# A change to a kernel

A Trainium2 kernel in raw Bass. Each change is traced through the code before it is run; then its result is given, and at the end why.

## The inputs

From the reference program:

~~~python
D_MODEL = 1024
BATCH = 1
SEQ = 256
DEPTH = 2
GRID_W = 64
CTX_LEN = 256
EPS = 1e-6
M_HEADS = 4
M_DH = D_MODEL // M_HEADS
M_WIDTH = M_HEADS * M_DH
M_CHUNK = 128
A_HEADS = 8
A_DH = D_MODEL // (2 * A_HEADS)
A_WIDTH = A_HEADS * 2 * A_DH
Q_BLOCK = 128
ROPE_BASE = 10000.0
H_WIDTH = D_MODEL
H_EMB = 33
H_FFN = 64
H_DECAY_MIN_PCT = 0.3
H_DECAY_MAX_PCT = 1.5
SHORT_CONV = 3
N_EXPERTS = 32
N_GROUPS = 4
TOPK_GROUPS = 1
TOP_K = 2
D_EXPERT = 512
MOE_BLOCK = 128
IN_SPLITS = (M_WIDTH, M_WIDTH, M_WIDTH, M_WIDTH, 4 * M_HEADS,
             A_WIDTH, A_WIDTH, A_WIDTH,
             H_WIDTH, H_WIDTH, H_WIDTH,
             3 * D_MODEL)
D_IN = sum(IN_SPLITS)
kernel_name = 'hybrid_mlstm_diffattn_hyena_moe_dit'
~~~

The reference program's inputs, by name, type and shape:

~~~text
x: float32 [1, 256, 1024]
c: float32 [1, 1024]
ctx: float32 [1, 256, 1024]
c_ctx: float32 [1024]
mod_w: float32 [2, 1024, 6144]
mod_b: float32 [2, 6144]
norm1_g: float32 [2, 1024]
norm2_g: float32 [2, 1024]
w_in: float32 [2, 1024, 13328]
merge_b: float32 [2, 3072]
m_conv_w: float32 [2, 3, 2048]
m_conv_b: float32 [2, 2048]
m_gate_b: float32 [2, 16]
m_norm_g: float32 [2, 256]
a_qnorm_g: float32 [2, 64]
a_knorm_g: float32 [2, 64]
a_lambda: float32 [2, 4, 64]
a_subln_g: float32 [2, 128]
h_conv_w: float32 [2, 3, 3072]
h_conv_b: float32 [2, 3072]
h_ffn_w1: float32 [2, 33, 64]
h_ffn_b1: float32 [2, 64]
h_ffn_w2: float32 [2, 64, 64]
h_ffn_b2: float32 [2, 64]
h_ffn_w3: float32 [2, 64, 2048]
h_freq: float32 [2, 64]
h_decay: float32 [2, 2048]
h_bias: float32 [2, 1024]
w_br_m: float32 [2, 1024, 1024]
w_br_a: float32 [2, 1024, 1024]
w_br_h: float32 [2, 1024, 1024]
w_out: float32 [2, 1024, 1024]
router_w: float32 [1024, 32]
router_b: float32 [32]
e_w1: float32 [2, 32, 1024, 512]
e_w3: float32 [2, 32, 1024, 512]
e_w2: float32 [2, 32, 512, 1024]
~~~

## The kernel

This version passes the check below. Parts that the changes do not touch are left out, as marked.

~~~python
import math
from contextlib import ExitStack, contextmanager
import numpy as np
import concourse.bass as bass
from concourse import mybir
P = 128
D = 1024
KC = D // P
SEQ = 256
NTOK = 2 * SEQ
DEPTH = 2
EPS = 1e-6
M_HEADS, M_DH = 4, 256
A_HEADS, A_DH = 8, 64
N_EXP, N_GRP, D_EXP, TOP_K = 32, 4, 512, 2
# ... lines 16 to 18 left out
SLOT = 128
# ... lines 20 to 35 left out
N_COLS = 217
# ... lines 37 to 60 left out
class Ahead:
    def __init__(self, nc, name):
        self.rounded, self.split, self.done = (nc.alloc_semaphore(f"{name}_{what}") for what in ("rounded", "split", "done"))
# ... lines 64 to 100 left out
        last = pe.matmul(out, lhs(k), rhs(k), start=(k == 0), stop=(k == n - 1))
# ... lines 102 to 107 left out
def remainder(v, lo, raw, hi):
    return v.tensor_tensor(lo, raw, hi.bitcast(F32), ALU.subtract)
def split_accumulate(pe, out, lhs, rhs, n, before=None):
# ... lines 111 to 116 left out
        last = pe.matmul(out, l_hi, r_lo, start=False, stop=(k == n - 1))
# ... lines 118 to 143 left out
def gate_products(pe, K, l, branch, ahead, s, ks):
# ... lines 145 to 148 left out
    w_hi, w_lo = gate_weights(K, branch, s)
# ... lines 150 to 152 left out
        last = pe.matmul(out, w_hi[:, k, :], K.Hlo[:, k, t0:], start=False, stop=(k == KC - 1))
# ... lines 154 to 208 left out
def stage_norm_filter(nc, K, l):
# ... lines 210 to 213 left out
    with stage(nc, *names) as (consts_in, late_consts_in, ones_set, tanh_done, silu_done, modulated, rows_copied, mod_turned, mod_step, layer_done, sin_in, sin_done,
# ... lines 215 to 238 left out
        rows = K.f(166, 512)
        two_pi_lo = 2 * math.pi - two_pi_hi
        K.mix_ahead = following = Ahead(nc, f"hyena{l}")
# ... lines 242 to 525 left out
def stage_hyena(nc, K, l):
    t0, ns = spans(l)
    nt = ns * SEQ
    names = ("tile_in0", "tile_in1", "tile_used", "projected", "centred", "convolved", "z_ready", "z_turned",
             "z_copied", "analysed", "mixed", "synthesised", "descaled", "unit_out", "chain", "w_rounded", "w_split", "cond_in", "cond_tanh", "cond_ready", "mod_in0", "mod_in1", "modulated")
    with stage(nc, *names) as (tile_in0, tile_in1, tile_used, projected, centred, convolved, z_ready, z_turned,
# ... lines 532 to 537 left out
        K.merge_ahead = ahead = Ahead(nc, f"merge{l}2")
        granules_ahead = K.mix_ahead
        raw = [K.ring(s).rearrange("p (j k c) -> p j k c", j=3, k=KC) for s in range(2)]
        W = [[halves(K, 124 + 24 * s + 8 * j, 128 + 24 * s + 8 * j, KC * P, KC) for j in range(3)] for s in range(2)]
# ... lines 542 to 593 left out
        def _(pe):
            def project(u, s, j, before=None):
# ... lines 596 to 598 left out
                w_hi, w_lo = W[s][j]
# ... lines 600 to 708 left out
        def _(v):
# ... lines 710 to 752 left out
            def modulate(n):
                v.wait_ge(mod_in[n % 2], n // 2 * 16 + 16)
                w = next_mod_tile(K, n)[0].rearrange("p (c n) -> p c n", c=2)
                for c in range(2):
                    v.scalar_tensor_tensor(out=w[:, c, :], in0=w[:, c, :], scalar=0.5, in1=cond, op0=ALU.mult, op1=ALU.mult,
                                           accum_out=K.mod[:, G1 + 2 * (3 * KC + n) + c, 1:2]).then_inc(modulated, 1)
# ... lines 759 to 800 left out
def stage_merge(nc, K, l, branch, first):
    t0, ns = spans(l)
    nt = ns * SEQ
    order = {2: 0, 1: 1, 0: 2}[branch]
    with stage(nc, "tile_in0", "tile_in1", "cond_in", "cond_tanh", "cond_ready", "mod_in0", "mod_in1", "modulated", "mod_step", "first_rounded", "gate_split", "w_rounded", "w_split", "y_rounded", "y_split", "projected", "tanh_done", "gated",
# ... lines 806 to 811 left out
        K.mix_ahead = following = Ahead(nc, f"mix{l}{branch}")
# ... lines 813 to 817 left out
        GW = [gate_weights(K, branch, s) for s in range(2)]
        VW = [value_weights(K, branch, s) for s in range(2)]
        presplit = branch != 1
        y_hi, y_lo = halves(K, *{2: (164, 180), 1: (132, 148), 0: (128, 144)}[branch], KC * NTOK, KC)
        th = [K.f((104 if branch else 194) + 2 * s, nt) for s in range(2)]
        bank = lambda s, j: gate_bank(branch, s) + j
# ... lines 824 to 859 left out
        def _(pe):
            pe.sem_inc(merged, 2)
            def unit(u, s, gated_ahead=False):
                pe.wait_ge(w_split, u + 1)
                if not gated_ahead:
                    pe.wait_ge(merged, u + 1)
                    w_hi, w_lo = GW[s]
# ... lines 867 to 944 left out
        def _(v):
# ... lines 946 to 966 left out
            def modulate(u, s):
# ... lines 968 to 970 left out
                for c in range(2):
                    for i, st in enumerate(streams):
                        products = w[:, c, :] if i else K.ps[:, 4 + 2 * c:6 + 2 * c, :].rearrange("p b n -> p (b n)")
                        v.scalar_tensor_tensor(out=products, in0=w[:, c, :], scalar=0.5, in1=cond[:, i, :], op0=ALU.mult, op1=ALU.mult,
                                               accum_out=K.mod[:, G1 + 2 * (mod_from + u) + c, st:st + 1]).then_inc(modulated, 1)
# ... lines 976 to 1025 left out
def stage_out(nc, K, l):
    t0, ns = spans(l)
    nt = ns * SEQ
    with stage(nc, "tile_in0", "tile_in1", "projected", "added", "squared", "summed", "w_rounded", "w_split", "y_rounded",
               "y_split") as (tile_in0, tile_in1, projected, added, squared, summed, w_rounded, w_split, y_rounded,
# ... lines 1031 to 1034 left out
        W = [halves(K, 168, 176, KC * 256, KC), halves(K, 88, 96, KC * 256, KC)]
        weights_of = lambda u: W[u % 2] if u else first_out(K)
        y_hi, y_lo = halves(K, 48, 152, KC * NTOK, KC)
# ... lines 1038 to 1050 left out
        def _(pe):
            pe.sem_inc(added, 4 * ns)
            for u in range(KC // 2):
                s = u % 2
                w_hi, w_lo = weights_of(u)
# ... lines 1056 to 1116 left out
def stage_attention(nc, K, l):
    t0, ns = spans(l)
    nt = ns * SEQ
# ... lines 1120 to 1126 left out
    with stage(nc, *names) as (consts_in, tile_in0, tile_in1, lam_step, lam_sum, q_projected, k_projected, v_projected,
# ... lines 1128 to 1132 left out
        K.merge_ahead = ahead = Ahead(nc, f"merge{l}1")
        values_ahead = K.mix_ahead
        W = [halves(K, 160 + 8 * j, 164 + 8 * j, KC * P, KC) for j in range(3)]
# ... lines 1136 to 1169 left out
        def _(pe):
# ... lines 1171 to 1178 left out
            def products(j, t, ks, ahead_of=None):
                w_hi, w_lo = ahead_of or W[(1, 2, 0)[j]]
# ... lines 1181 to 1460 left out
def stage_mlstm(nc, K, l):
    t0, ns = spans(l)
    nt = ns * SEQ
# ... lines 1464 to 1469 left out
    with stage(nc, *names) as (raw_in0, raw_in1, w_rounded, w_split, qk_projected, centred, tapped, tanhed, qk_ready, v_projected,
# ... lines 1471 to 1485 left out
        W = [K.f(109 + 8 * i, 4 * NTOK).rearrange("p (b t) -> p b t", b=4) for i in range(2)]
        den = K.f(125, 16)
        K.merge_ahead = ahead = Ahead(nc, f"merge{l}0")
# ... lines 1489 to 1496 left out
        junk = K.f(126, 256)
# ... lines 1498 to 1500 left out
        parts = [(b, t0 if b < 2 else SEQ) for b in range(4)]
# ... lines 1502 to 1526 left out
        def _(pe):
# ... lines 1528 to 1545 left out
            def project_qk(h):
                for j in range(4):
# ... lines 1548 to 1553 left out
                    w_hi, w_lo = granule(h, j)
# ... lines 1555 to 1569 left out
            def project_o(h):
                for c in range(2):
                    w_hi, w_lo = granule(h, 6 + c)
# ... lines 1573 to 1736 left out
        def _(v):
# ... lines 1738 to 1747 left out
            def gate_scans():
                v.wait_ge(gates_ahead.done, 1)
                v.tensor_scalar(g, K.ps[:, GATE_BANK, :], K.cols[:, l, C_GB:C_GB + 1], None, ALU.add).then_inc(biased, 1)
# ... lines 1751 to 1906 left out
def stage_moe(nc, K, l):
    t0, ns = spans(l)
    nt = ns * SEQ
    T = nt // P
    A = TOP_K * nt
    SC = A // P
    S = SLOT // 2
    HF = D_EXP // 2
# ... lines 1915 to 1923 left out
    with stage(nc, *names) as (rooted, scaled, normed, v_normed, h_split, slots_ready, rows_made, rows_copied, diags, w_ready, pt_ready, y_rounded, y_split, consts_in, logits, logits_copied, logits_turned, exped, routed, counted, h_turned,
# ... lines 1925 to 1929 left out
        direct = ns == 1
        slot_at, over_at, place_of = (K.f(88 + 0.25 * i, n) for i, n in enumerate((N_EXP, 16, 1)))
# ... lines 1932 to 1934 left out
        xg = [K.f(16 + 2 * s, KC * S).rearrange("p (k t) -> p k t", k=KC) for s in range(2)]
        th = [K.f(20 + s, HF) for s in range(2)]
        part, g = K.f(22, HF), K.f(23, HF)
# ... lines 1938 to 1941 left out
        dest = K.route[:, 0:2 * T].rearrange("p (t j) -> p t j", j=2)
        wsel = K.route[:, 8:8 + 2 * T].rearrange("p (t j) -> p t j", j=2)
# ... lines 1944 to 2013 left out
        def lower_one(pe, k, s, fs=range(4)):
            for f in fs:
                for h in range(2):
                    last = pe.matmul(lowered(k)[h * S:h * S + S, :], gT[s][:, f % 2, f // 2, :], w2[s][:, f, h * 512:h * 512 + 512],
# ... lines 2018 to 2023 left out
        def tanh_one(act, k, s):
            act.wait_ge(half_up, k + 1)
            act.activation(th[s], raised(0), ACT.Tanh, scale=0.5).then_inc(tanh_done, 1)
        def copy_turned(act, k, s):
            act.wait_ge(g_turned, k + 1)
            act.activation(gT[s], raised(0).rearrange("p (j h t) -> p j h t", j=2, h=2), ACT.Copy).then_inc(g_copied, 1)
        def gate_half(v, k, s):
            v.wait_ge(tanh_done, k + 1)
            v.scalar_tensor_tensor(out=part, in0=th[s], scalar=1.0, in1=raised(0), op0=ALU.add,
                                   op1=ALU.mult).then_inc(gate_step, 1)
        def gate_whole(v, k):
            v.wait_ge(up, k + 1)
# ... lines 2036 to 2041 stand in the diff
            return last
        def keep(v, s, r):
            return v.tensor_copy(ys[:, :, bass.ds(r, S)].rearrange("p (h m) t -> p m h t", h=2),
                                 K.ps[:, 4 * s + 3, :].rearrange("p (m h t) -> p m h t", m=4, h=2))
        with nc.Block() as block:
# ... lines 2047 to 2051 left out
            h_hi, h_lo = (K.r(kib, T * D).rearrange("p (t d) -> p t d", t=T) for kib in (68 + 4 * T, 68))
# ... lines 2053 to 2057 left out
            place = lambda n: (n % T, slice(n // T * 512, n // T * 512 + 512))
# ... lines 2059 to 2099 left out
            def _(pe):
# ... lines 2101 to 2124 left out
                for m, n in enumerate(early_turns):
                    turn(n)
                    if ns == 2 and m == 0:
                        pe.wait_ge(logits_copied, 1)
                        pe.transpose(K.ps[:, 3, P:2 * P], logit_rows, K.ident).then_inc(logits_turned, 1)
# ... lines 2130 to 2136 left out
                for j in range(T):
                    last = pe.matmul(within[:, j + 1:T + 1, :], K.ones, both[:, j:j + 1, :].to_broadcast([P, T - j, 32]),
                                     start=False, stop=(j == T - 1))
                last.then_inc(counted, 1)
                def gather(n):
                    d, c = n % KC, n // KC
                    if n == 0:
                        pe.wait_ge(h_split, T)
                    if n == 4:
                        pe.wait_ge(h_split, 2 * T)
                    if n >= 4:
                        pe.wait_ge(gathered, n - 3)
                    for q in range(2 * T):
                        if d == 0 and q % 2 == 0:
                            pe.wait_ge(onehot, c * T + q // 2 + 1)
                        last = pe.matmul(K.ps[:, 4 + n % 4, :], (h_hi, h_lo)[q % 2][:, q // 2, d * P:d * P + P],
                                         oh[:, q // 2, c * 512:c * 512 + 512], start=(q == 0), stop=(q == 2 * T - 1))
                    last.then_inc(sorted_, 1)
# ... lines 2155 to 2163 left out
                if direct:
                    gather_early()
                    pe.wait_ge(early_copied, 2)
                    raise_both(pe, 0, 0)
                    for n in range(4):
                        gather(n)
# ... lines 2170 to 2175 stand in the diff
                    for n in range(n_first):
                        gather(n)
                pe.wait_ge(starts_ready, 1)
                for m, j in enumerate((0, 1, 4, 5) if EXTRAS else (0, 1)):
                    last = pe.transpose(K.ps[0:1, starts_bank, m * P:m * P + P], eb[:, j:j + 1], K.ident)
# ... lines 2181 to 2186 stand in the diff
            def _(act):
                act.activation(rstd, total, ACT.Ln, scale=1.0 / D, bias=K.eps).then_inc(rooted, 1)
                act.wait_ge(rooted, 1)
# ... lines 2190 to 2198 left out
                def rounded(ns_):
                    for m in ns_:
                        act.wait_ge(h_turned, m + 1)
                        i, d = place(turns[m])
                        act.activation(h_hi[:, i, d], turn_bank(turns[m]), ACT.Copy).then_inc(h_copied, 1)
                rounded(range(2))
                act.wait_ge(logits, 1)
                if ns == 2:
                    act.activation(logit_rows, K.ps[:, 3, 0:P], ACT.Copy).then_inc(logits_copied, 1)
# ... lines 2208 to 2213 left out
                if direct:
                    act.preload_act_table(ACT.Exp)
                    both_xg = K.f(16, 2 * KC * S).rearrange("p (s k t) -> p k s t", s=2, k=KC)
                    for m in range(2):
                        act.wait_ge(early_made, m + 1)
                        act.activation(both_xg[:, 4 * m:4 * m + 4], K.ps[:, 2 + m, :].rearrange("p (k s t) -> p k s t", k=4, s=2),
                                       ACT.Copy).then_inc(early_copied, 1)
                    tanh_one(act, 0, 0)
                for n in range(KC * A // 512):
                    d, c = n % KC, n // KC
# ... lines 2224 to 2229 stand in the diff
            @block.vector
            def _(v):
                ch = Chain(v, chain)
# ... lines 2233 to 2244 left out
                def rest(n):
                    v.wait_ge(h_copied, turns.index(n) + 1)
                    i, d = place(n)
                    remainder(v, h_lo[:, i, d], turn_bank(n), h_hi[:, i, d]).then_inc(h_split, 1)
# ... lines 2249 to 2292 left out
                if direct:
                    within = counts[:, 0:T * 32].rearrange("p (t e) -> p t e", e=32)[:, :, 0:2]
                    do(v.scalar_tensor_tensor(out=early_rank, in0=within, scalar=1.0, in1=both[:, :, 0:2], op0=ALU.add, op1=ALU.mult))
                    v.tensor_tensor(early_oh.rearrange("p t (s n) -> p t s n", s=2),
                                    slot_iota[:, 1:S + 1].rearrange("p (a b n) -> p a b n", a=1, b=1).to_broadcast([P, T, 2, S]),
                                    early_rank.rearrange("p t (s a) -> p t s a", a=1).to_broadcast([P, T, 2, S]),
                                    ALU.is_equal).then_inc(early_marked, 1)
# ... lines 2300 to 2321 left out
                for c in range(A // 512):
                    at = slice(c * 512, c * 512 + 512)
                    for i in range(T):
                        do(v.tensor_scalar(oh[:, i, at], slot_iota[:, at], dest[:, i, 0:1], None, ALU.is_equal))
                        v.scalar_tensor_tensor(out=oh[:, i, at], in0=slot_iota[:, at], scalar=dest[:, i, 1:2], in1=oh[:, i, at].bitcast(F32),
                                               op0=ALU.is_equal, op1=ALU.add).then_inc(onehot, 1)
# ... lines 2328 to 2395 left out
                else:
                    do(v.tensor_copy(ints[:, START:START + 32], start[0:1, :]))
                    for i, j in enumerate((1, 4)):
                        do(v.tensor_scalar(over_rows[:, 16 * i:16 * i + 16], K.ident[:, 0:16], eb[:, j:j + 1], None, ALU.mult))
                v.sem_inc(starts_ready, 1)
                if direct:
                    gate_half(v, 0, 0)
                    gate_whole(v, 0)
                    do(v.tensor_scalar(place_of, K.pidx, S - 0.5, -float(S), ALU.is_gt, ALU.mult))
                    do(v.tensor_tensor(place_of, place_of, K.pidx, ALU.add))
                    own_slots(slot_at, start, cum, ALU.is_lt)
# ... lines 2407 to 2411 left out
                for j, o in enumerate((first, second)):
                    do(v.tensor_tensor(prod, o, s_, ALU.mult))
                    do(v.tensor_reduce(wsel[:, :, j:j + 1], prod, AX.X, ALU.add))
                do(v.tensor_tensor(wsum.rearrange("p (t a) -> p t a", a=1), wsel[:, :, 0:1], wsel[:, :, 1:2], ALU.add))
# ... lines 2416 to 2421 stand in the diff
                v.wait_ge(starts_turned, 1)
                do(v.tensor_copy(ints[:, OVER_E:OVER_E + 16], K.ps[0:1, starts_bank, 0:16]))
                do(v.tensor_copy(ints[:, OVER_S:OVER_S + 16], K.ps[0:1, starts_bank, P:P + 16]))
                if EXTRAS:
                    do(v.tensor_copy(ints[:, EXPERT:EXPERT + BLOCKS], K.ps[0:1, 0, 2 * P:2 * P + BLOCKS]))
                    do(v.tensor_copy(ints[:, START:START + BLOCKS], K.ps[0:1, 0, 3 * P:3 * P + BLOCKS]))
# ... lines 2428 to 2446 stand in the diff
                number = lambda eng: eng.value_load(ints[0:1, OVER_N:OVER_N + 1], min_val=0, max_val=n_over)
                @block.sync
                def _(sp):
                    refill = lambda *a: refill_direct(sp, *a)
                    refill_direct(sp, 1, 1, parts=(2,))
                    with sp.Fori(0, (FIRST - 2 - OPEN) // 2) as i:
                        for s in range(2):
                            refill(i * 2 + (s + OPEN), s)
# ... lines 2455 to 2459 left out
                    with sp.Fori(0, over_steps) as i:
                        with sp.If(n > i * OVER_STEP):
                            for b in (i * OVER_STEP + j for j in range(OVER_STEP)):
                                e = sp.value_load(ints[0:1, bass.ds(b + OVER_E, 1)], min_val=0, max_val=N_EXP - 1)
# ... lines 2464 to 2475 left out
                def _(pe):
                    def combine(s, begin=False, end=False):
                        for m in range(4):
                            for n, y in enumerate((y_hi[s], y_lo[s])):
                                for h in range(2):
                                    half = slice(h * S, h * S + S)
# ... lines 2482 to 2502 stand in the diff
                        combine(1 - s).then_inc(combined, 1)
                        turn_one(pe, k)
                        lower_whole(pe, k, s)
                    def finish(k, s, end=False):
                        pe.wait_ge(y_split, k + 1)
                        combine(s, end=end).then_inc(combined, 1)
                    turn_one(pe, 1)
                    lower_whole(pe, 1, 1)
                    for s in range(2):
                        expert(OPEN + s, s, first=s == 0)
                    with pe.Fori(0, (FIRST - 2 - OPEN) // 2) as i:
                        for s in range(2):
                            expert(i * 2 + (s + 2 + OPEN), s)
# ... lines 2516 to 2551 left out
                def _(act):
                    def weighed(k, s):
                        act.wait_ge(down_done, k + 1)
                        act.wait_ge(pt_ready, k + 1)
                        if not (isinstance(k, int) and k < 2):
# ... lines 2557 to 2569 stand in the diff
                    for s in range(2):
                        expert(OPEN + s, s, first=s == 0)
                    with act.Fori(0, (FIRST - 2 - OPEN) // 2) as i:
                        for s in range(2):
                            expert(i * 2 + (s + 2 + OPEN), s)
                    n = number(act)
                    act.wait_ge(combined, FIRST)
                    with act.Fori(0, over_steps) as i:
                        with act.If(n > i * OVER_STEP):
                            for b in (i * OVER_STEP + j for j in range(OVER_STEP)):
# ... lines 2580 to 2583 left out
                                act.activation(gT[0], raised(0).rearrange("p (j h t) -> p j h t", j=2, h=2), ACT.Copy).then_inc(o_copied, 1)
                                act.wait_ge(o_down, b + 2)
                                act.wait_ge(o_placed, b + 1)
                                act.wait_ge(o_combined, b + 1)
                                act.activation(y_hi[0], lowered(b), ACT.Copy, scale=w_slot[0]).then_inc(o_rounded, 1)
                    act.wait_ge(o_combined, n + 1)
                    for m in range(LAST):
                        expert(FIRST + m, m % 2)
                @block.vector
                def _(v):
# ... lines 2594 to 2630 stand in the diff
                                               op0=ALU.mult, op1=ALU.subtract).then_inc(y_split, 1)
                    def expert(k, s, then=True, alone=False):
# ... lines 2633 to 2639 stand in the diff
                        v.wait_ge(g_turned, k + 1)
                    v.sem_inc(taken, 2)
# ... lines 2642 to 2655 stand in the diff
                    with v.Fori(0, (FIRST - 4 - OPEN) // 2) as i:
                        for s in range(2):
                            expert(i * 2 + (s + 2 + OPEN), s)
                    for k in range(FIRST - 2, FIRST):
                        expert(k, k % 2, then=False)
                    split(FIRST - 1, 1)
                    v.wait_ge(combined, FIRST)
# ... lines 2663 to 2665 left out
                    with v.Fori(0, over_steps) as i:
                        with v.If(n > i * OVER_STEP):
                            for b in (i * OVER_STEP + j for j in range(OVER_STEP)):
                                r = v.value_load(ints[0:1, bass.ds(b + OVER_S, 1)], min_val=0, max_val=A)
                                slot = over_at[:, bass.ds(b, 1)]
# ... lines 2671 to 2677 stand in the diff
                                v.wait_ge(o_step, b + 2)
                                v.wait_ge(o_up, b + 2)
                                v.scalar_tensor_tensor(out=g, in0=part, scalar=0.5, in1=raised(1), op0=ALU.mult,
# ... lines 2681 to 2687 stand in the diff
                    for m in range(2):
                        take(FIRST + m, m)
                    v.wait_ge(o_combined, n + 1)
                    for m in range(LAST):
                        expert(FIRST + m, m % 2, then=m < LAST - 2, alone=m == 0)
                    split(N_EXP - 1, 1)
                    v.wait_ge(combined, N_EXP)
                    for d in range(KC):
                        v.scalar_tensor_tensor(out=K.X[:, d, SEQ:], in0=total_of(d), scalar=K.mod[:, 48 * l + G2 + d, 1:2],
# ... lines 2697 to 2699 left out
        tiled = lambda a: a.rearrange("p (t n) -> p t n", t=T)
        d_dest, w_hi, w_lo = ([tiled(K.r(kib + 2 * j, nt)) for j in range(2)] for kib in (32, 36, 40))
        w_raw = [tiled(K.f(44 + 2 * j, nt)) for j in range(2)]
        rows = K.f(48, 4 * nt).rearrange("p (r t) -> p r t", r=4)
        junk = [K.f(56 + 4 * n, 2 * nt) for n in range(2)]
        slot_of, w_slot = (K.f(64 + 0.25 * n, SC) for n in range(2))
        with nc.Block() as block:
            number = lambda eng: eng.value_load(ints[0:1, OVER_N:OVER_N + 1], min_val=0, max_val=n_over)
            @block.sync
            def _(sp):
                def refill(p, s, k, block, freed=None):
                    e = sp.value_load(ints[0:1, bass.ds(block + EXPERT, 1)], min_val=0, max_val=N_EXP - 1) if EXTRAS else p + 2
                    for i, sem in enumerate((half_up, up, down_done)):
# ... lines 2713 to 2746 left out
            def _(pe):
# ... lines 2748 to 2752 left out
                def row(r):
                    parts = [(hi, None) for hi in (d_dest[r],)] if r < 2 else [(w_hi[r - 2], w_lo[r - 2])]
                    out = K.ps[:, (2, 6, 2, 6)[r], 0:nt]
                    pe.wait_ge(diags, (2, 2, 8, 8)[r])
                    if r >= 2:
                        pe.wait_ge(rows_copied, r - 1)
                    for hi, lo in parts:
                        last = pe.matmul(out, K.ones_r, hi.rearrange("p t n -> p (t n)"), start=True, stop=lo is None)
                        if lo is not None:
                            last = pe.matmul(out, K.ones_r, lo.rearrange("p t n -> p (t n)"), start=False, stop=True)
                    last.then_inc(rows_made, 1)
                def expert(k, s, p=None, first=False, rows=False, after_extra=False):
# ... lines 2765 to 2773 left out
                    if rows:
                        pe.wait_ge(rows_copied, 4)
# ... lines 2776 to 2798 left out
                with pe.Fori(0, over_steps) as i:
                    with pe.If(n > i * OVER_STEP):
                        for b in (i * OVER_STEP + j for j in range(OVER_STEP)):
# ... lines 2802 to 2812 left out
                            pe.wait_ge(o_stored, b + 1)
                            turn_back(pe, 0).then_inc(o_back, 1)
                pe.wait_ge(o_stored, n + 1)
                last_blocks()
            @block.scalar
            def _(act):
                act.preload_act_table(ACT.Exp)
                def expert(e, s, with_rows=False):
                    act.wait_ge(half_up, e + 1)
                    act.activation(th[s], K.ps[:, 4 * s, 0:HF], ACT.Tanh, scale=0.5).then_inc(tanh_done, 1)
                    if with_rows:
                        for r in range(4):
                            act.wait_ge(rows_made, r + 1)
                            act.activation(rows[:, r, :], K.ps[:, (2, 6, 2, 6)[r], 0:nt], ACT.Copy).then_inc(rows_copied, 1)
                    act.wait_ge(g_turned, e + 1)
                    act.activation(gT[s], gated_turned(s), ACT.Copy).then_inc(g_copied, 1)
                    act.wait_ge(down_done, e + 1)
                    act.activation(y[s], K.ps[:, 4 * s + 2, :], ACT.Copy).then_inc(y_out, 1)
# ... lines 2831 to 2837 left out
                with act.Fori(0, over_steps) as i:
                    with act.If(n > i * OVER_STEP):
                        for b in (i * OVER_STEP + j for j in range(OVER_STEP)):
                            act.wait_ge(o_half, b + 2)
                            act.wait_ge(o_step, b + 1)
                            act.activation(th[0], K.ps[:, 0, 0:HF], ACT.Tanh, scale=0.5).then_inc(o_tanh, 1)
                            act.wait_ge(o_turned, b + 1)
                            act.activation(gT[0], gated_turned(0), ACT.Copy).then_inc(o_copied, 1)
                            act.wait_ge(o_down, b + 2)
                            act.wait_ge(o_back, b + 1)
                            act.activation(y[0], K.ps[:, 2, :], ACT.Copy).then_inc(o_out, 1)
# ... lines 2849 to 2852 left out
            def _(v):
                def take(e, s):
                    r = v.value_load(ints[0:1, bass.ds(e + START, 1)], min_val=0, max_val=A)
                    v.tensor_copy(xg[s], xs[:, :, bass.ds(r, S)]).then_inc(taken, 1)
# ... lines 2857 to 2861 left out
                def diagonals():
                    v.wait_ge(taken, BLOCKS)
                    for c in range(SC):
                        v.tensor_scalar(slot_of[:, c:c + 1], K.pidx, float(c * P), None, ALU.add).then_inc(slots_ready, 1)
                    spread = lambda out, cols: v.tensor_tensor(out, K.ident.rearrange("p (a n) -> p a n", a=1).to_broadcast([P, T, P]),
                                                               cols.to_broadcast([P, T, P]), ALU.mult)
                    for j in range(2):
                        spread(d_dest[j], dest[:, :, j:j + 1]).then_inc(diags, 1)
                    for j in range(2):
                        spread(w_raw[j], wsel[:, :, j:j + 1]).then_inc(diags, 1)
                        spread(w_hi[j], wsel[:, :, j:j + 1]).then_inc(diags, 1)
                    v.wait_ge(diags, 6)
                    for j in range(2):
                        remainder(v, w_lo[j], w_raw[j], w_hi[j]).then_inc(diags, 1)
                def weigh(cs):
                    v.wait_ge(slots_ready, SC)
                    v.wait_ge(rows_copied, 4)
                    for c in cs:
                        if c >= 2:
                            v.wait_ge(w_ready, c - 1)
                        v.scalar_tensor_tensor(out=junk[c % 2], in0=rows[:, 0:2, :].rearrange("p r t -> p (r t)"), scalar=slot_of[:, c:c + 1],
                                               in1=rows[:, 2:4, :].rearrange("p r t -> p (r t)"), op0=ALU.is_equal, op1=ALU.mult,
                                               accum_out=w_slot[:, c:c + 1]).then_inc(w_ready, 1)
# ... lines 2885 to 2912 left out
                def last_blocks(extra):
# ... lines 2914 to 2916 left out
                    v.wait_ge(o_stored, extra + 1)
# ... lines 2918 to 2925 left out
                    v.wait_ge(w_ready, SC)
# ... lines 2927 to 2931 left out
                v.sem_inc(o_stored, 1)
                v.sem_inc(o_back, 1)
                with v.Fori(0, over_steps) as i:
                    with v.If(n > i * OVER_STEP):
                        for b in (i * OVER_STEP + j for j in range(OVER_STEP)):
                            r = v.value_load(ints[0:1, bass.ds(b + OVER_S, 1)], min_val=0, max_val=A)
                            v.wait_ge(o_up, b + 1)
                            v.tensor_copy(xg[0], xs[:, :, bass.ds(r, S)]).then_inc(o_taken, 1)
# ... lines 2940 to 2947 left out
                            v.wait_ge(o_stored, b + 1)
                            keep(v, 0, r).then_inc(o_stored, 1)
                last_blocks(n)
                v.wait_ge(stored, BLOCKS + 2)
        with nc.Block() as block:
            y_hi, y_lo = (K.r(kib, SC * D).rearrange("p (c d) -> p c d", c=SC) for kib in (104, 136))
            pt = K.r(32, SC * nt).rearrange("p (c t) -> p c t", c=SC)
# ... lines 2955 to 2961 left out
            def _(v):
                def place(c):
                    v.tensor_scalar(pt[:, c, :], rows[:, 0, :], slot_of[:, c:c + 1], None, ALU.is_equal).then_inc(combine_step, 1)
                    v.wait_ge(combine_step, c + 1)
                    v.scalar_tensor_tensor(out=pt[:, c, :], in0=rows[:, 1, :], scalar=slot_of[:, c:c + 1], in1=pt[:, c, :].bitcast(F32),
                                           op0=ALU.is_equal, op1=ALU.add).then_inc(pt_ready, 1)
                for c in range(SC):
                    place(c)
                    for n in (2 * c, 2 * c + 1):
                        at = slice(n % 2 * 512, n % 2 * 512 + 512)
                        v.wait_ge(y_rounded, n + 1)
                        v.scalar_tensor_tensor(out=y_lo[:, c, at], in0=K.ps[:, n % 2, :], scalar=w_slot[:, c:c + 1], in1=y_hi[:, c, at].bitcast(F32),
                                               op0=ALU.mult, op1=ALU.subtract).then_inc(y_split, 1)
# ... lines 2975 to 3016 left out
def build(nc, A):
    K = Core(A)
    LEFT.clear()
    with ExitStack() as ctx:
        sb = lambda n, s, d=F32: ctx.enter_context(nc.sbuf_tensor(n, s, d))
# ... lines 3022 to 3024 left out
        def place(kib, n):
            at = int(kib * 256)
            assert at + n <= CUT * 256 or at >= CUT * 256, (kib, n)
            return low[:, at:at + n] if at < CUT * 256 else high[:, at - CUT * 256:at - CUT * 256 + n]
# ... lines 3029 to 3032 left out
        K.f, K.r = place, rounded_at
        K.i = lambda kib, n: place(kib, n).bitcast(I32)
        K.ring = lambda s, n=3072: place(64 + 12 * s, n)
        chunked = lambda kib: K.f(kib, KC * NTOK).rearrange("p (k t) -> p k t", k=KC)
        K.X, K.H, K.Y, K.YB = chunked(0), chunked(16), chunked(32), chunked(48)
        K.dft = K.f(172, 4 * 2 * SEQ).rearrange("p (c t n) -> p c t n", c=4, t=2)
        K.spec = K.f(180, 2 * 2 * D).rearrange("p (c f n) -> p c f n", c=2, f=2)
        K.neg_m = K.f(132, 8 * NTOK).rearrange("p (r t) -> p r t", r=8)
        K.gate_cols = K.f(148, 2 * 4 * 36).rearrange("p (j t r) -> p j t r", j=2, t=4)
        K.masks = K.f(150, 2 * 2 * SEQ).rearrange("p (d b t) -> p d b t", d=2, b=2)
        K.hs = K.f(154, 4 * D).rearrange("p (t h c) -> p t h c", t=4, h=M_HEADS)
        K.og = K.YB
        K.Hhi, K.Hlo = (K.r(kib, KC * NTOK).rearrange("p (k t) -> p k t", k=KC) for kib in (16, 88))
        ident = sb("ident", [P, P]); K.ident = ident[:, :]
        ones = sb("ones", [P, P]); K.ones = ones[:, :]
        ones_r = sb("ones_rounded", [P, P], F32R); K.ones_r = ones_r[:, :]
        group64 = sb("group64", [P, P]); K.group64 = group64[:, :]
        rot = sb("rot", [P, P]); K.rot = rot[:, :]
        before = sb("before", [P, P]); K.before = before[:, :]
        iota = sb("iota", [P, 32]); K.iota = iota[:, :]
        cols = sb("cols", [P, DEPTH * N_COLS]); K.cols = cols[:, :].rearrange("p (l n) -> p l n", l=DEPTH)
# ... lines 3054 to 3063 left out
        ps = ctx.enter_context(nc.psum_tensor("ps", [P, 8, 512], F32))
        K.ps = ps[:, :, :]
        K.early = Early(nc, 4)
        K.first = Transfers(nc, "first_in", 13)
# ... lines 3068 to 3116 left out
def lay_out(inp):
# ... lines 3118 to 3128 left out
    cols = np.zeros((DEPTH, P, N_COLS), f)
# ... lines 3130 to 3146 left out
        for row, src in ((0, 0), (32, 8), (64, 4), (96, 12)):
# ... lines 3148 to 3190 left out
~~~

## The check

Each version is built for the chip and then run in the instruction-level simulator with its race detector on. The run must end, and the outputs must be finite and agree with the reference within bounds. A version can fail by a data race, a semaphore race, a deadlock, NaN or inf, wrong values, a read of memory that it has not written, or a refusal by the build. The simulator fills memory that was never written with NaN and refuses most reads of bytes that still belong to an earlier tile.

## Change 1, to the kernel above

~~~diff
--- before.py
+++ after.py
@@ -2036,6 +2036,57 @@
             v.wait_ge(gate_step, k + 1)
             v.scalar_tensor_tensor(out=g, in0=part, scalar=0.5, in1=raised(1), op0=ALU.mult,
                                    op1=ALU.mult).then_inc(gated, 1)
+        if direct:
+            xg = [K.f(16 + 2 * s, KC * S).rearrange("p (k t) -> p k t", k=KC) for s in range(2)]
+            y_hi, y_lo = ([K.r(kib + 2 * s, 512) for s in range(2)] for kib in (26, 62))
+            pt = [K.r(66 + s, nt) for s in range(2)]
+            rows = K.f(100, 4 * nt).rearrange("p (r t) -> p r t", r=4)
+            junk = K.f(30, 2 * nt)
+            w_slot = [K.f(61 + 0.25 * s, 1) for s in range(2)]
+            tiled = lambda a: a.rearrange("p (t n) -> p t n", t=T)
+            d_dest, w_hi, w_lo = ([tiled(K.r(kib + j, nt)) for j in range(2)] for kib in (92, 94, 96))
+            w_raw = [tiled(K.f(98 + j, nt)) for j in range(2)]
+            total_of = lambda j: K.ps[:, 4 + j // 2, j % 2 * SEQ:j % 2 * SEQ + SEQ]
+            row_bank = lambda r: K.ps[:, r % 2, HF:HF + nt]
+        def row(pe, r):
+            pe.wait_ge(diags, 2 if r < 2 else 8)
+            if r >= 2:
+                pe.wait_ge(rows_copied, r - 1)
+            parts = [d_dest[r]] if r < 2 else [w_hi[r - 2], w_lo[r - 2]]
+            for n, piece in enumerate(parts):
+                last = pe.matmul(row_bank(r), K.ones_r, piece.rearrange("p t n -> p (t n)"), start=(n == 0), stop=(n == len(parts) - 1))
+            last.then_inc(rows_made, 1)
+        def diagonals(v):
+            spread = lambda out, cols: v.tensor_tensor(out, K.ident.rearrange("p (a n) -> p a n", a=1).to_broadcast([P, T, P]),
+                                                       cols.to_broadcast([P, T, P]), ALU.mult)
+            for j in range(2):
+                spread(d_dest[j], dest[:, :, j:j + 1]).then_inc(diags, 1)
+            for j in range(2):
+                spread(w_raw[j], wsel[:, :, j:j + 1]).then_inc(diags, 1)
+                spread(w_hi[j], wsel[:, :, j:j + 1]).then_inc(diags, 1)
+            v.wait_ge(diags, 6)
+            for j in range(2):
+                remainder(v, w_lo[j], w_raw[j], w_hi[j]).then_inc(diags, 1)
+        def weigh(v, s, slot):
+            v.scalar_tensor_tensor(out=junk, in0=rows[:, 0:2, :].rearrange("p r t -> p (r t)"), scalar=slot,
+                                   in1=rows[:, 2:4, :].rearrange("p r t -> p (r t)"), op0=ALU.is_equal, op1=ALU.mult,
+                                   accum_out=w_slot[s])
+            return v.tensor_scalar(pt[s], rows[:, 0, :], slot, None, ALU.is_equal)
+        def mark(v, s, slot):
+            return v.scalar_tensor_tensor(out=pt[s], in0=rows[:, 1, :], scalar=slot, in1=pt[s].bitcast(F32),
+                                          op0=ALU.is_equal, op1=ALU.add)
+        def seat(v, k, s):
+            slot = slot_at[:, bass.ds(k, 1)]
+            if not (isinstance(k, int) and k < 2):
+                v.wait_ge(combined, k - 1)
+                v.wait_ge(y_split, k)
+            else:
+                v.wait_ge(rows_copied, 4)
+            if not (isinstance(k, int) and k == 0):
+                v.wait_ge(pt_ready, k)
+            weigh(v, s, slot).then_inc(w_ready, 1)
+            v.wait_ge(w_ready, k + 1)
+            mark(v, s, slot).then_inc(pt_ready, 1)
         def turn_back(pe, s):
             for m in range(4):
                 last = pe.transpose(K.ps[:, 4 * s + 3, m * P:m * P + P], y[s][:, m * P:m * P + P], K.ident)
@@ -2170,6 +2221,8 @@
                     turn_one(pe, 0)
                     lower_whole(pe, 0, 0)
                     raise_both(pe, 1, 1)
+                    row(pe, 0)
+                    row(pe, 1)
                     n_first = 4
                 else:
                     n_first = KC * A // 512 * 3 // 4
@@ -2181,6 +2234,9 @@
                 if direct:
                     last = pe.matmul(limits, K.ones, over_rows, start=True, stop=True)
                 last.then_inc(starts_turned, 1)
+                if direct:
+                    row(pe, 2)
+                    row(pe, 3)
                 for n in range(n_first, KC * A // 512):
                     gather(n)
             @block.scalar
@@ -2224,6 +2280,9 @@
                     if direct and n == 4:
                         copy_turned(act, 0, 0)
                         tanh_one(act, 1, 1)
+                        for r in range(4):
+                            act.wait_ge(rows_made, r + 1)
+                            act.activation(rows[:, r, :], row_bank(r), ACT.Copy).then_inc(rows_copied, 1)
                     act.wait_ge(sorted_, n + 1)
                     act.activation(xs[:, d, c * 512:c * 512 + 512], K.ps[:, 4 + n % 4, :], ACT.Copy).then_inc(gathered, 1)
                 act.wait_ge(gathered, KC * A // 512)
@@ -2416,6 +2475,7 @@
                 do(v.reciprocal(wsum, wsum))
                 do(v.tensor_tensor(wsel, wsel, wsum.rearrange("p (t a) -> p t a", a=1).to_broadcast([P, T, 2]), ALU.mult))
                 if direct:
+                    diagonals(v)
                     v.wait_ge(g_turned, 1)
                     gate_half(v, 1, 1)
                     gate_whole(v, 1)
@@ -2428,19 +2488,10 @@
                 if direct:
                     do(v.tensor_copy(over_limits, limits))
                     own_slots(over_at, over_limits[:, 0:16], over_limits[:, 16:32], ALU.is_ge)
+                    for k in range(2):
+                        seat(v, k, k)
                 v.wait_ge(onehot, T * A // 512)
         if direct:
-            xg = [K.f(16 + 2 * s, KC * S).rearrange("p (k t) -> p k t", k=KC) for s in range(2)]
-            y_hi, y_lo = ([K.r(kib + 2 * s, 512) for s in range(2)] for kib in (26, 62))
-            pt = [K.r(66 + s, nt) for s in range(2)]
-            rows = K.f(68, 4 * nt).rearrange("p (r t) -> p r t", r=4)
-            junk = K.f(72, 2 * nt)
-            w_slot = [K.f(74 + 0.25 * s, 1) for s in range(2)]
-            tiled = lambda a: a.rearrange("p (t n) -> p t n", t=T)
-            d_dest, w_hi, w_lo = ([tiled(K.r(kib + j, nt)) for j in range(2)] for kib in (76, 78, 80))
-            w_raw = [tiled(K.f(82 + j, nt)) for j in range(2)]
-            total_of = lambda j: K.ps[:, 4 + j // 2, j % 2 * SEQ:j % 2 * SEQ + SEQ]
-            row_bank = lambda r: K.ps[:, 6 + r % 2, 0:nt]
             LAST, OPEN = 8, 2
             FIRST = N_EXP - LAST
             with nc.Block() as block:
@@ -2482,21 +2533,10 @@
                                     last = pe.matmul(total_of(4 * h + m), y[half, m * P:m * P + P], pt[s][half, :],
                                                      start=(begin and m % 2 == 0 and n == 0), stop=(end and m % 2 == 1 and n == 1))
                         return last
-                    def row(r):
-                        pe.wait_ge(diags, 2 if r < 2 else 8)
-                        if r >= 2:
-                            pe.wait_ge(rows_copied, r - 1)
-                        parts = [d_dest[r]] if r < 2 else [w_hi[r - 2], w_lo[r - 2]]
-                        for n, part in enumerate(parts):
-                            last = pe.matmul(row_bank(r), K.ones_r, part.rearrange("p t n -> p (t n)"), start=(n == 0), stop=(n == len(parts) - 1))
-                        last.then_inc(rows_made, 1)
                     def expert(k, s, first=False):
                         pe.wait_ge(taken, k + 1)
                         raise_both(pe, k, s)
                         if first:
-                            for r in range(4):
-                                row(r)
-                            pe.wait_ge(rows_copied, 4)
                             pe.wait_ge(y_split, 1)
                             combine(0, begin=True).then_inc(combined, 1)
                         pe.wait_ge(y_split, k)
@@ -2557,13 +2597,10 @@
                             act.wait_ge(combined, k - 1)
                         act.activation(y_hi[s], lowered(k), ACT.Copy, scale=w_slot[s]).then_inc(y_rounded, 1)
                     def expert(k, s, first=False):
-                        tanh_one(act, k, s)
                         if first:
-                            for r in range(4):
-                                act.wait_ge(rows_made, r + 1)
-                                act.activation(rows[:, r, :], row_bank(r), ACT.Copy).then_inc(rows_copied, 1)
                             for m in range(2):
                                 weighed(m, m)
+                        tanh_one(act, k, s)
                         copy_turned(act, k, s)
                         weighed(k, s)
                     copy_turned(act, 1, 1)
@@ -2594,37 +2631,6 @@
                     def take(k, s):
                         r = v.value_load(ints[0:1, bass.ds(k + START, 1)], min_val=0, max_val=A)
                         v.tensor_copy(xg[s], xs[:, :, bass.ds(r, S)]).then_inc(taken, 1)
-                    def diagonals():
-                        spread = lambda out, cols: v.tensor_tensor(out, K.ident.rearrange("p (a n) -> p a n", a=1).to_broadcast([P, T, P]),
-                                                                   cols.to_broadcast([P, T, P]), ALU.mult)
-                        for j in range(2):
-                            spread(d_dest[j], dest[:, :, j:j + 1]).then_inc(diags, 1)
-                        for j in range(2):
-                            spread(w_raw[j], wsel[:, :, j:j + 1]).then_inc(diags, 1)
-                            spread(w_hi[j], wsel[:, :, j:j + 1]).then_inc(diags, 1)
-                        v.wait_ge(diags, 6)
-                        for j in range(2):
-                            remainder(v, w_lo[j], w_raw[j], w_hi[j]).then_inc(diags, 1)
-                    def weigh(s, slot):
-                        v.scalar_tensor_tensor(out=junk, in0=rows[:, 0:2, :].rearrange("p r t -> p (r t)"), scalar=slot,
-                                               in1=rows[:, 2:4, :].rearrange("p r t -> p (r t)"), op0=ALU.is_equal, op1=ALU.mult,
-                                               accum_out=w_slot[s])
-                        return v.tensor_scalar(pt[s], rows[:, 0, :], slot, None, ALU.is_equal)
-                    def mark(s, slot):
-                        return v.scalar_tensor_tensor(out=pt[s], in0=rows[:, 1, :], scalar=slot, in1=pt[s].bitcast(F32),
-                                                      op0=ALU.is_equal, op1=ALU.add)
-                    def place(k, s):
-                        slot = slot_at[:, bass.ds(k, 1)]
-                        if not (isinstance(k, int) and k < 2):
-                            v.wait_ge(combined, k - 1)
-                            v.wait_ge(y_split, k)
-                        else:
-                            v.wait_ge(rows_copied, 4)
-                        if not (isinstance(k, int) and k == 0):
-                            v.wait_ge(pt_ready, k)
-                        weigh(s, slot).then_inc(w_ready, 1)
-                        v.wait_ge(w_ready, k + 1)
-                        mark(s, slot).then_inc(pt_ready, 1)
                     def split(k, s):
                         v.wait_ge(y_rounded, k + 1)
                         v.scalar_tensor_tensor(out=y_lo[s], in0=lowered(k), scalar=w_slot[s], in1=y_hi[s].bitcast(F32),
@@ -2633,7 +2639,7 @@
                         if not alone:
                             split(k - 1, 1 - s)
                         gate_half(v, k, s)
-                        place(k, s)
+                        seat(v, k, s)
                         gate_whole(v, k)
                         if then:
                             take(k + 2, s)
@@ -2642,14 +2648,12 @@
                     for k in range(2):
                         v.wait_ge(up, k + 1)
                         take(OPEN + k, k)
-                    diagonals()
                     v.wait_ge(g_turned, 2)
+                    split(0, 0)
+                    split(1, 1)
                     gate_half(v, OPEN, 0)
                     gate_whole(v, OPEN)
-                    for k in range(2):
-                        place(k, k)
-                        split(k, k)
-                    place(OPEN, 0)
+                    seat(v, OPEN, 0)
                     take(OPEN + 2, 0)
                     v.wait_ge(g_turned, OPEN + 1)
                     expert(OPEN + 1, 1)
@@ -2671,7 +2675,7 @@
                                 v.wait_ge(o_up, b + 1)
                                 v.tensor_copy(xg[0], xs[:, :, bass.ds(r, S)]).then_inc(o_taken, 1)
                                 v.wait_ge(o_combined, b + 1)
-                                weigh(0, slot).then_inc(o_placed, 1)
+                                weigh(v, 0, slot).then_inc(o_placed, 1)
                                 v.wait_ge(o_tanh, b + 1)
                                 v.scalar_tensor_tensor(out=part, in0=th[0], scalar=1.0, in1=raised(0), op0=ALU.add,
                                                        op1=ALU.mult).then_inc(o_step, 1)
@@ -2681,7 +2685,7 @@
                                                        op1=ALU.mult).then_inc(o_gated, 1)
                                 v.wait_ge(o_placed, b + 1)
                                 v.wait_ge(o_rounded, b + 1)
-                                mark(0, slot).then_inc(o_stored, 1)
+                                mark(v, 0, slot).then_inc(o_stored, 1)
                                 v.wait_ge(o_stored, b + 1)
                                 v.scalar_tensor_tensor(out=y_lo[0], in0=lowered(b), scalar=w_slot[0], in1=y_hi[0].bitcast(F32),
                                                        op0=ALU.mult, op1=ALU.subtract).then_inc(o_split, 1)
~~~

### Trace

1. Hunks in order.
- (a) The `direct` names move ahead of the first block. `rows` goes from 68 to 100 KiB, `junk` 72 to 30, `w_slot` 74 to 61, `d_dest/w_hi/w_lo/w_raw` 76..83 to 92..99. `row_bank` goes from banks 6/7, columns 0:256, to banks 0/1, columns 256:512. `row`, `diagonals`, `weigh`, `mark` and `seat` (formerly `place`) become outer functions.
- (b) PE, first block: `row(pe, 0)`, `row(pe, 1)` after `raise_both(pe, 1, 1)`.
- (c) PE: rows 2 and 3 after `starts_turned`, before gathers 4..7.
- (d) ACT at `n == 4`: four row copies after `tanh_one(act, 1, 1)`.
- (e) DVE: `diagonals(v)` after `wsel` is scaled.
- (f) DVE: `seat` for k=0,1 after `own_slots(over_at, ...)`.
- (g) Second block: PE loses the rows and a `rows_copied` wait; ACT puts `weighed(0)`, `weighed(1)` before `tanh_one(2)`; DVE splits 0 and 1 before `gate_half(2)`, then `seat(2)`. The overflow calls gain an argument.

2. Sizes with `direct`: ns=1, nt=256, T=2, A=512, S=64, HF=256. `rows` is 4*256*4 = 4 KiB, 100..104. `junk` is 2 KiB, 30..32, above `y_hi` at 26..30. `d_dest` to `w_raw` take 1 KiB each, 92..100. `w_slot` takes 4 bytes per partition at 61 and 61.25. `pt` is 66..68, just under `h_lo` at 68..76; `h_hi` is 76..84. The old addresses 68..83 would have hit live `h_lo/h_hi` during gathers, and the new ones do not. `slot_at`, `over_at` and `place_of` begin at 88, 88.25 and 88.5. The places of `xs`, `oh`, `eb`, `over_rows` and the weights are left out, so their overlap with 92..104 or 61 cannot be tested here.

3. Is `wsel` complete when `diagonals` reads it? The producer is `do(v.tensor_tensor(wsel, wsel, ...))`. The operand of `do` is already emitted when `do` runs, so its wait can only follow the instruction. This matches the `oh` code, where a plain instruction directly reads what the preceding `do` wrote. `w_raw` and `w_hi` reach their consumer through `v.wait_ge(diags, 6)`: two `d_dest` plus four spreads. The two remainders bring it to 8, which is the PE's wait for rows 2 and 3.

4. Can the first block deadlock? DVE increments `starts_ready`, gates expert 0, then runs `diagonals` without an outside wait. PE gathers 0..3, turns 0, lowers 0, raises 1, then row 0 at `diags` >= 2. ACT at n=4 has passed `sorted_` 4, copies turned 0, does tanh 1, then waits `rows_made` 1. Rows 0 and 1 arrive. Row 2 needs `diags` 8 and `rows_copied` 1, and row 3 needs `rows_copied` 2; ACT supplies both before its `rows_made` 3 wait matters. Then gather 4 needs `gathered` 1, long since met. DVE at `gate_half(1)` needs `tanh_done` 2, which ACT gives before the row copies. `seat(0)` needs `rows_copied` 4. Every wait has a supplier earlier in its queue, so there is no cycle.

5. `seat` trips. k=0: wait `rows_copied` 4, weigh, `w_ready` 1, mark, `pt_ready` 1. k=1: wait `pt_ready` 1, so `junk` is free again; `w_ready` 2; `pt_ready` 2. k=2: `combined` 1, `y_split` 2, `pt_ready` 2 before overwriting slot 0; PE has then finished `combine(0)`. A middle loop trip k=10 waits `combined` 9 and `y_split` 10, as before. `slot_at` was finished through `own_slots` ahead of the over limits.

6. Second block order. ACT: `copy_turned(1)`, `weighed(0)`, `weighed(1)`, `tanh_one(2)`. `weighed(1)` needs `down_done` 2 from `lower_whole(pe, 1, 1)`, whose turned gate comes from that first copy. DVE waits `g_turned` 2, then split 0 and 1 on `y_rounded` 1 and 2, then `gate_half(2)`. PE raises expert 2 before waiting `y_split` 1, so ACT's tanh 2 finds `half_up` 3. No cycle appears. The removed `rows_copied` wait protected banks 6 and 7 from `combine`, and those banks no longer hold rows.

7. Now the new PSUM place. `row_bank` is `K.ps[:, r % 2, HF:HF + nt]`: row 0 and row 2 in bank 0, row 1 and row 3 in bank 1, all 128 partitions. Where is `raised`? Its definition is left out. Banks 4..7 belong to the gathers and totals; the early copies use 2 and 3. Each half is HF=256 columns, and the new columns start exactly at HF in banks 0 and 1, so the halves appear to be banks 0 and 1, columns 0:256. The bytes are then disjoint. `start=True` clears only bits, after `raise_both` has closed its groups, so the values survive.

8. Disjoint columns do not settle it. The Trainium skill's PSUM page states that two engines on one bank and quadrant at once collide, whichever columns, reads against reads included, so the guard must be by bank. What orders bank 0? PE finishes the first half of `raise_both(pe, 1, 1)` and `half_up` reaches 2. ACT, in `tanh_one(act, 1, 1)`, reads `raised(0)` in bank 0. PE goes from the second half straight into `row(pe, 0)`, whose only wait is `diags` >= 2. `diags` comes from DVE, whose `diagonals` stands before the wait on tanh. Nothing makes row 0 wait for `tanh_done` 2. A PE write in bank 0 and the ACT read in bank 0 are unordered.

9. Does a later wait repair the others? Row 2 waits `rows_copied` 1, which follows tanh 1 on the ACT queue, so ACT is covered. DVE is not: `gate_half(v, 1, 1)` reads `raised(0)` once `tanh_done` is 2, exactly while ACT runs `act.activation(rows[:, r, :], row_bank(r), ...)` on bank 0 and PE may write row 2 there. `gate_whole(v, 1)` reads `raised(1)` in bank 1 beside row 1's copy and row 3's write, with no `gated` wait in `row`. These are three more unordered same-bank pairs. The old rows in banks 6 and 7 sat apart from every gate read and alternated banks behind `rows_copied`.

10. Other operands: `K.ones_r` against F32R pieces stays as it was, with 256 output columns inside one bank. ACT reads PSUM and writes SBUF; no GpSimd or DMA touches PSUM. `weigh(v, 0, slot)` and `mark(v, 0, slot)` match the new signatures.

11. Weighing: waits, counts and visible SBUF addresses hold. The finding is bank sharing between row products and gate operands of expert 1, unordered on the printed waits. It rests on `raised` lying in banks 0 and 1 and on the check treating a bank as the unit; by bytes alone the change would probably pass. The forecast is a data race as a PSUM bank conflict, first at row 0 against tanh 1 or in the gate reads just after.

Verdict before the run: it fails with a data race (chance of passing: 39 in 100).

### Result

The version failed with a data race.

~~~text
PsumBankConflict: PSUM bank conflict (core 0): PE WRITE(ps) and the earlier DVE READ(ps) both use PSUM bank 0, partitions 0-31, and nothing orders them: the earlier instruction is DVE instruction #2282 and engine PE is only synchronized with DVE instructions through #2275.
Prior Instruction I-20418 : DVE TensorScalarPtr wait:S[tanh_done_0]>=2 out=[dt.float32@low_arena_set+5632:[[26624, 128], [1, 256]]] in=[dt.float32@low_arena_set+5376:[[26624, 128], [1, 256]], 1, dt.float32@ps_set:[[4096, 128], [1, 256]]] op0=AluOpType.add reverse0=False op1=AluOpType.mult reverse1=False apply_transpose=False is_tensor_scalar_addr=False is_scalar_tensor_tensor=True is_tensor_tensor_scan=False negate_second_output=False  update:S[gate_step_0]++1
Current Instruction I-20117 :  PE Matmult wait:S[diags_0]>=2 out=[dt.float32@ps_set+256:[[4096, 128], [1, 256]]] in=[dt.float32r@rounded_92_256_19883_set:[[256, 128], [1, 256]], dt.float32r@ones_rounded_set:[[128, 128], [1, 128]]] start_tensor_calc=True stop_tensor_calc=True tile_size=(128, 128) tile_position=(0, 0)  update:S[rows_made_0]++1
~~~

## Trying a fix

Steps 8 and 9 found this: row 0's Matmult, waiting only on `diags_0` >= 2, meets DVE #2282, the `tanh_done_0` >= 2 read of `gate_half(v, 1, 1)`, in bank 0. The repair can put both row banks behind expert 1's gate; `gated` >= 2 covers every reader.

~~~diff
--- before.py
+++ after.py
@@ -2222,4 +2222,5 @@
                     lower_whole(pe, 0, 0)
                     raise_both(pe, 1, 1)
+                    pe.wait_ge(gated, 2)
                     row(pe, 0)
                     row(pe, 1)
~~~

`gated` reaches 2 only after `gate_whole(v, 1)`, which follows `gate_half` and tanh 1, so banks 0 and 1 are free before row 0. PE has already given `g_turned` 1 and `half_up` 2, and DVE reaches `starts_turned` only after that gate, so no cycle is seen. The remaining risk is left-out placement: `rows`, `pt` or `junk` may overlap live bytes in the first block. A pass is likelier than not. Chance of passing: 73 in 100.

The patched version passed the check.

The run confirms that the wait cures the fault without deadlock, and that the space overlaps feared in left-out lines did not fail the check; it was not run on a chip. Row 0 and all PE work behind it now give up their overlap with expert 1's gate. Row 0 itself needs only `gate_half(v, 1, 1)`: `gate_step` >= 2 there, with `gated` >= 2 before row 1, would be the finer order. That split was not run, and it rests on `raised(1)` lying in bank 1, which the left-out definition does not show.

## Why change 1 failed

The PSUM page of the Trainium skill guards by bank and quadrant, so disjoint columns do not help. `diags` is raised before the gate read on DVE and cannot cover it. Before the change the rows stood in banks 6 and 7, apart from the gate operands. A chip would be harmed if the accesses overlapped: the page reports `PSUM_COLLISION`, status 1004 and wrong reads.

The trace in hindsight. Steps 7 to 9 decided it. The reported pair is row 0 against `gate_half(v, 1, 1)`; step 8 set row 0 against ACT's tanh, and step 9 set that gate read against row 2 and the row copies, so neither paired these two, though step 11 came near, and the try's "Steps 8 and 9 found this" says too much. Step 9, "three more unordered same-bank pairs", is false: it lists four (row copy in bank 0, row 2's write, row 1's copy, row 3's write). Its "exactly while ACT runs" was not established. Step 7's place for `raised` rested on left-out lines; the message settles bank 0, columns 0 to 255, for `raised(0)`, and settles that the check goes by bank and quadrant, not by bytes. That `raised(1)` lies in bank 1, and with it the pairs named there, still rests on left-out lines. The patched version keeps the rows in banks 0 and 1 and orders all of these pairs through `gated` >= 2.

To carry over. When a change moves a PSUM result into a bank whose other columns hold operands still to be read, check that the new write, and the copy that reads the result out, are each ordered, in one direction or the other, against every access of another engine to that bank and quadrant, whichever columns it touches; a semaphore raised before the read does not put the write after it.
